# A change to a kernel

A Trainium2 kernel in raw Bass for eight cores. Each change is traced through the code before it is run; then its result is given, and at the end why.

## The reference

~~~python
import jax, jax.numpy as jnp
from jax import lax
import numpy as np
D_MODEL = 1024
BATCH = 8
SEQ = 4096
DEPTH = 1
MLSTM_HEADS = 4
MLSTM_DIM = D_MODEL
MLSTM_HEAD_DIM = MLSTM_DIM // MLSTM_HEADS
MLSTM_CHUNK = 64
CONV_WIDTH = 3
SGU_DIM = D_MODEL
SGU_GROUPS = 8
SGU_GROUP_DIM = SGU_DIM // SGU_GROUPS
SGU_CHUNK = 128
FF_DIM = 4 * D_MODEL
N_BRANCH = 2
N_GATE_ROWS = 4
F_BIAS_LO = 3.0
F_BIAS_HI = 6.0
EPS = 1e-6
IN_SIZES = (2 * MLSTM_DIM, MLSTM_DIM, MLSTM_DIM, SGU_DIM, SGU_DIM, N_BRANCH * D_MODEL, N_GATE_ROWS * MLSTM_HEADS)
D_IN = 2 * MLSTM_DIM + MLSTM_DIM + MLSTM_DIM + SGU_DIM + SGU_DIM + N_BRANCH * D_MODEL + N_GATE_ROWS * MLSTM_HEADS
kernel_name = 'hybrid_mlstm_sgu_block'
def rmsnorm(x, g):
    xf = x.astype(jnp.float32)
    y = xf * lax.rsqrt(jnp.mean(xf * xf, axis=-1, keepdims=True) + EPS)
    return (y * g.astype(jnp.float32)).astype(x.dtype)
def layernorm(x, g, b):
    xf = x.astype(jnp.float32)
    mu = jnp.mean(xf, axis=-1, keepdims=True)
    var = jnp.mean(jnp.square(xf - mu), axis=-1, keepdims=True)
    y = (xf - mu) * lax.rsqrt(var + EPS) * g.astype(jnp.float32) + b.astype(jnp.float32)
    return y.astype(x.dtype)
def modulate(h, shift, scale):
    return h * (1 + scale[:, None, :]) + shift[:, None, :]
def centred_conv(x, w, b):
    pad = CONV_WIDTH // 2
    S = x.shape[1]
    xp = jnp.pad(x, ((0, 0), (pad, pad), (0, 0)))
    y = b
    for j in range(CONV_WIDTH):
        y = y + xp[:, j:j + S, :] * w[j]
    return y
def mlstm_scan(q, k, v, li, lf):
    B, H, S, dk = q.shape
    dv = v.shape[-1]
    L = MLSTM_CHUNK
    NC = S // L
    def chunks(a):
        return jnp.moveaxis(a.reshape((B, H, NC, L) + a.shape[3:]), 2, 0)
    mask = jnp.tril(jnp.ones((L, L), dtype=bool))
    def step(carry, xs):
        C, n, m = carry
        qc, kc, vc, lic, lfc = xs
        b = jnp.cumsum(lfc, axis=-1)
        bL = b[..., -1]
        Dm = b[..., :, None] - b[..., None, :] + lic[..., None, :]
        Dm = jnp.where(mask, Dm, -jnp.inf)
        inter = b + m[..., None]
        m_t = jnp.maximum(inter, jnp.max(Dm, axis=-1))
        w_inter = jnp.exp(inter - m_t)
        P = jnp.exp(Dm - m_t[..., None]) * jnp.einsum('bhtd,bhsd->bhts', qc, kc)
        num = w_inter[..., None] * jnp.einsum('bhtd,bhde->bhte', qc, C) + jnp.einsum('bhts,bhse->bhte', P, vc)
        den = w_inter * jnp.einsum('bhtd,bhd->bht', qc, n) + jnp.sum(P, axis=-1)
        h = num / jnp.maximum(jnp.abs(den), jnp.exp(-m_t))[..., None]
        g = bL[..., None] - b + lic
        m_new = jnp.maximum(bL + m, jnp.max(g, axis=-1))
        wk = jnp.exp(g - m_new[..., None])[..., None] * kc
        decay = jnp.exp(bL + m - m_new)
        C_new = decay[..., None, None] * C + jnp.einsum('bhsd,bhse->bhde', wk, vc)
        n_new = decay[..., None] * n + jnp.sum(wk, axis=-2)
        return (C_new, n_new, m_new), h
    init = (jnp.zeros((B, H, dk, dv), jnp.float32),
            jnp.zeros((B, H, dk), jnp.float32),
            jnp.zeros((B, H), jnp.float32))
    _, hs = lax.scan(step, init, (chunks(q), chunks(k), chunks(v), chunks(li), chunks(lf)))
    return jnp.moveaxis(hs, 0, 2).reshape(B, H, S, dv)
def mlstm_bidirectional(q, k, v, gates):
    fwd = mlstm_scan(q, k, v, gates[0], jax.nn.log_sigmoid(gates[1]))
    flip = lambda a: jnp.flip(a, axis=2)
    bwd = mlstm_scan(flip(q), flip(k), flip(v), flip(gates[2]), flip(jax.nn.log_sigmoid(gates[3])))
    return fwd + flip(bwd)
def spatial_gating(u, v, ln_g, ln_b, w_s, b_s):
    B, S, _ = v.shape
    NC = S // SGU_CHUNK
    vn = layernorm(v, ln_g, ln_b).reshape(B, NC, SGU_CHUNK, SGU_GROUPS, SGU_GROUP_DIM)
    s = jnp.einsum('gpq,bnqgc->bnpgc', w_s, vn) + b_s.T[None, None, :, :, None]
    return u * s.reshape(B, S, SGU_DIM)
def hybrid_layer(x, mod, norm1_g, norm2_g, w_in, b_if, conv_w, conv_b, mh_g,
                 ln_v_g, ln_v_b, w_s, b_s, w_out, w1, w2):
    B, S, _ = x.shape
    H, dh = MLSTM_HEADS, MLSTM_HEAD_DIM
    sh1, sc1, g1, sh2, sc2, g2 = jnp.split(mod, 6, axis=-1)
    h = modulate(rmsnorm(x, norm1_g), sh1, sc1)
    z = h @ w_in
    cuts = []
    acc = 0
    for sz in IN_SIZES[:-1]:
        acc += sz
        cuts.append(acc)
    qk, v_a, o_a, u_b, v_b, mg_pre, if_pre = jnp.split(z, cuts, axis=-1)
    qk = jax.nn.silu(centred_conv(qk, conv_w, conv_b))
    q_a, k_a = jnp.split(qk, 2, axis=-1)
    def heads(a):
        return a.reshape(B, S, H, dh).transpose(0, 2, 1, 3).astype(jnp.float32)
    qh = heads(q_a) * (dh ** -0.5)
    kh = heads(k_a)
    vh = heads(v_a)
    gates = (if_pre.reshape(B, S, N_GATE_ROWS, H) + b_if).transpose(2, 0, 3, 1).astype(jnp.float32)
    hA = mlstm_bidirectional(qh, kh, vh, gates)
    hA = hA * lax.rsqrt(jnp.mean(hA * hA, axis=-1, keepdims=True) + EPS)
    hA = hA.transpose(0, 2, 1, 3).reshape(B, S, MLSTM_DIM) * mh_g.astype(jnp.float32)
    y_a = hA.astype(x.dtype) * jax.nn.sigmoid(o_a)
    y_b = spatial_gating(jax.nn.gelu(u_b, approximate=False), jax.nn.gelu(v_b, approximate=False),
                         ln_v_g, ln_v_b, w_s, b_s)
    gate_a, gate_b = jnp.split(jax.nn.sigmoid(mg_pre), 2, axis=-1)
    mix = gate_a * y_a + gate_b * y_b
    x = x + g1[:, None, :] * (mix @ w_out)
    h2 = modulate(rmsnorm(x, norm2_g), sh2, sc2)
    x = x + g2[:, None, :] * (jnp.square(jax.nn.relu(h2 @ w1)) @ w2)
    return x
def setup_inputs(seed: int = 0) -> dict:
    key = jax.random.key(seed)
    ks = jax.random.split(key, 20)
    D = D_MODEL
    H = MLSTM_HEADS
    nrm = jax.random.normal
    f32 = jnp.float32
    x = nrm(ks[0], (BATCH, SEQ, D), f32)
    c = nrm(ks[1], (BATCH, D), f32)
    w_ada = nrm(ks[2], (DEPTH, D, 6 * D), f32) * (0.5 * D ** -0.5)
    b_ada = 0.01 * nrm(ks[3], (DEPTH, 6 * D), f32)
    norm1_g = 1.0 + 0.01 * nrm(ks[4], (DEPTH, D), f32)
    norm2_g = 1.0 + 0.01 * nrm(ks[5], (DEPTH, D), f32)
    w_in = nrm(ks[6], (DEPTH, D, D_IN), f32) * D ** -0.5
    f_lin = jnp.linspace(F_BIAS_LO, F_BIAS_HI, H, dtype=f32)
    zeros_h = jnp.zeros((H,), f32)
    b_if = jnp.stack([zeros_h, f_lin, zeros_h, f_lin])[None] + 0.1 * nrm(ks[7], (DEPTH, N_GATE_ROWS, H), f32)
    conv_w = nrm(ks[8], (DEPTH, CONV_WIDTH, 2 * MLSTM_DIM), f32) * CONV_WIDTH ** -0.5
    conv_b = 0.01 * nrm(ks[9], (DEPTH, 2 * MLSTM_DIM), f32)
    mh_g = 1.0 + 0.01 * nrm(ks[10], (DEPTH, MLSTM_DIM), f32)
    ln_v_g = 1.0 + 0.01 * nrm(ks[11], (DEPTH, SGU_DIM), f32)
    ln_v_b = 0.01 * nrm(ks[12], (DEPTH, SGU_DIM), f32)
    w_s = nrm(ks[13], (DEPTH, SGU_GROUPS, SGU_CHUNK, SGU_CHUNK), f32) * SGU_CHUNK ** -0.5
    b_s = 1.0 + 0.1 * nrm(ks[14], (DEPTH, SGU_GROUPS, SGU_CHUNK), f32)
    w_out = nrm(ks[15], (DEPTH, D, D), f32) * D ** -0.5
    w1 = nrm(ks[16], (DEPTH, D, FF_DIM), f32) * D ** -0.5
    w2 = nrm(ks[17], (DEPTH, FF_DIM, D), f32) * FF_DIM ** -0.5
    normf_g = 1.0 + 0.01 * nrm(ks[18], (D,), f32)
    return {'x': x, 'c': c, 'w_ada': w_ada, 'b_ada': b_ada, 'norm1_g': norm1_g, 'norm2_g': norm2_g,
            'w_in': w_in, 'b_if': b_if, 'conv_w': conv_w, 'conv_b': conv_b, 'mh_g': mh_g,
            'ln_v_g': ln_v_g, 'ln_v_b': ln_v_b, 'w_s': w_s, 'b_s': b_s, 'w_out': w_out,
            'w1': w1, 'w2': w2, 'normf_g': normf_g}
def reference(x, c, w_ada, b_ada, norm1_g, norm2_g, w_in, b_if, conv_w, conv_b, mh_g,
              ln_v_g, ln_v_b, w_s, b_s, w_out, w1, w2, normf_g):
    c_act = jax.nn.silu(c)
    for l in range(DEPTH):
        mod = c_act @ w_ada[l] + b_ada[l]
        x = hybrid_layer(x, mod, norm1_g[l], norm2_g[l], w_in[l], b_if[l], conv_w[l], conv_b[l],
                         mh_g[l], ln_v_g[l], ln_v_b[l], w_s[l], b_s[l], w_out[l], w1[l], w2[l])
    return rmsnorm(x, normf_g)
~~~

## The kernel

This version passes the check below. Parts that the changes do not touch are left out, as marked.

~~~python
import numpy as np
import ml_dtypes
from contextlib import ExitStack
import concourse.bass as bass
import concourse.mybir as mybir
from concourse.bass_utils import run_bass_kernel_spmd
F32 = mybir.dt.float32
BF16 = mybir.dt.bfloat16
ALU = mybir.AluOpType
AF = mybir.ActivationFunctionType
D = 1024
S = 4096
# ... lines 13 to 15 left out
ARENA_WORDS = 52992
# ... lines 17 to 29 left out
class Op:
    __slots__ = ("eng", "fn", "deps", "gid", "seg", "signal", "dsem", "dval", "count", "occ", "lat",
                 "pos", "fin", "nrem", "succ", "rdy", "waits", "is_bar", "line", "soft", "_excl", "rank")
SYNC_LAT = 0.35
class Sched:
    def __init__(self):
        self.all = []
        self.res = {}
# ... lines 38 to 41 left out
    def R(self, *key):
        r = self.res.get(key)
        if r is None:
            r = Res(key)
            self.res[key] = r
        return r
    def op(self, eng, fn, reads=(), writes=(), dsem=None, occ=0.3, lat=None, pace=()):
        o = Op()
        o.eng = eng
        o.fn = fn
# ... lines 52 to 110 left out
    def alias(self, old, new):
        prev = []
        for key in old:
            r = self.R(*key)
            prev += ([r.lw] if r.lw is not None else []) + r.rd
        prev = list({o.gid: o for o in prev}.values())
        for key in new:
            r = self.R(*key)
            assert r.lw is None, key
            r.rd = list({o.gid: o for o in r.rd + prev}.values())
    def barrier(self):
        self.seg += 1
    def schedule(self):
# ... lines 124 to 126 left out
        for o in self.all:
            segs[o.seg].append(o)
        order = {e: [] for e in ENGS}
        for si, ops in enumerate(segs):
# ... lines 131 to 134 left out
            for o in ops:
                for d in o.deps:
                    d.succ.append(o)
# ... lines 138 to 147 left out
            while left:
                best = None
                for e in ENGS:
                    if ready[e]:
                        st = free[e]
                    elif pend[e]:
# ... lines 154 to 156 left out
                    if best is None or st < best[0]:
                        best = (st, e)
                st, e = best
# ... lines 160 to 168 left out
                seg_order[e].append(o)
# ... lines 170 to 181 left out
            bar.eng = "sp"; bar.fn = None; bar.gid = -1; bar.seg = si; bar.signal = False
            bar.dsem = None; bar.dval = 0; bar.count = 0; bar.is_bar = True
            bar.deps = [seg_order[e][-1] for e in ENGS if e != "sp" and seg_order[e]] + list(last_dma.values())
            seg_order["sp"].append(bar)
            if si + 1 < nseg:
                for e in ENGS:
                    if e != "sp":
                        b2 = Op()
                        b2.eng = e; b2.fn = None; b2.gid = -1; b2.seg = si; b2.signal = False
                        b2.dsem = None; b2.dval = 0; b2.count = 0; b2.is_bar = True
                        b2.deps = [bar]
                        seg_order[e].append(b2)
# ... lines 194 to 198 left out
        for e in ENGS:
            seen = {}
            for o in order[e]:
                need = {}
                for d in o.deps:
                    if d.gid in getattr(o, "soft", ()):
                        continue
                    if d.dsem is not None:
                        key, val = d.dsem, d.dval
                    else:
                        if d.eng == e and (e == "pe" or e == "sp" or d.gid in getattr(o, "soft", ())):
                            continue
                        key, val = d.eng, d.pos
                    if seen.get(key, -1) >= val:
                        continue
                    if key not in need or need[key][0] < val:
                        need[key] = (val, d)
                o.waits = []
                for key, (val, d) in need.items():
                    seen[key] = val
                    if d.dsem is None:
                        d.signal = True
                    o.waits.append(d)
# ... lines 222 to 228 left out
def build_program(debug=False):
    nc = bass.Bass("TRN2", target_bir_lowering=False)
    SCH = Sched()
    R = SCH.R
    def din(name, shape, dt=F32):
        return nc.dram_tensor(name, list(shape), dt, kind="ExternalInput").ap()
# ... lines 235 to 259 left out
    out = nc.dram_tensor("out", [S, D], F32, kind="ExternalOutput").ap()
    sk = "ExternalOutput" if debug else "Internal"
    mod_d = nc.dram_tensor("mod_d", [6 * D], F32, kind=sk).ap()
    mix_d = nc.dram_tensor("mix_d", [S, D], BF16, kind=sk).ap()
    hf_d = [nc.dram_tensor(f"hf{j}_d", [S, 256], F32, kind=sk).ap() for j in range(2)]
    wq_d = [nc.dram_tensor(f"wq{j}_d", [3, 128, 8, 256], BF16, kind=sk).ap() for j in range(4)]
    wg_d = [nc.dram_tensor(f"wg{j}_d", [128, 8, 512], BF16, kind=sk).ap() for j in range(4)]
    mixa_d = nc.dram_tensor("mixa_d", [S, D], BF16, kind=sk).ap()
    w1_d = nc.dram_tensor("w1_d", [8, 128, 8, 512], BF16, kind=sk).ap()
    w2_d = nc.dram_tensor("w2_d", [8, 128, 4, 1024], BF16, kind=sk).ap()
    wo_d = nc.dram_tensor("wo_d", [2, 128, 8, 512], BF16, kind=sk).ap()
    es = ExitStack()
    with es:
        arena = es.enter_context(nc.sbuf_tensor("arena", [128, ARENA_WORDS], F32))
        ps_all = es.enter_context(nc.psum_tensor("ps", [128, 4096], F32))[:, :]
        banks = [ps_all[:, i * 512:(i + 1) * 512] for i in range(8)]
        esem = {e: es.enter_context(nc.semaphore(f"sem_{e}")) for e in ENGS}
        nsem = [0]
        def new_dsem():
            nsem[0] += 1
            return DSem(es.enter_context(nc.semaphore(f"dsem{nsem[0]}")))
        ptr = [0]
        regions = []
        def alloc(shape, dt=F32, res=(), at=None):
# ... lines 284 to 293 left out
            keys = [k if isinstance(k, tuple) else (k,) for k in res]
# ... lines 295 to 299 left out
            regions.append((off, off + nb, keys))
            if old:
                SCH.alias(old, keys)
# ... lines 303 to 311 left out
        def PB(i):
            return R("bank", i)
# ... lines 314 to 318 left out
        def E(eng, fn, reads=(), writes=(), occ=0.3):
            return SCH.op(eng, fn, reads, writes, occ=occ)
        def DMA(q, o_ap, i_ap, reads, writes, sem, pace=(), **kw):
            if q == "pool" and sem is None:
                sem = new_dsem()
            nbytes = nfree(o_ap) * o_ap.shape[0] * (4 if o_ap.dtype == F32 else 2)
            return SCH.op(q, lambda e, o_ap=o_ap, i_ap=i_ap, kw=kw: e.dma_start(out=o_ap, in_=i_ap, **kw),
                          reads, writes, dsem=sem, pace=pace, occ=0.4 if q == "sp" else 0.9, lat=3.0 + nbytes / (280e3 if q == 'sp' else 100e3))
        def MMG(items, reads, writes, share=1):
            def fn(e, items=items):
                ins = None
                for (o_, l_, r_, st, sp) in items:
                    ins = e.matmul(o_, l_, r_, start=st, stop=sp)
                return ins
            t = 0.0
            for (o_, l_, r_, st, sp) in items:
                t += max(64, nfree(r_)) * 0.000417 * (4 if l_.dtype == F32 else 1) + 0.0025
            t /= share
            return SCH.op("pe", fn, reads, writes, occ=t, lat=t + 0.15)
        def TRG(items, reads, writes):
            def fn(e, items=items):
                ins = None
                for (o_, i_) in items:
                    ins = e.transpose(o_, i_, ident)
                return ins
            t = 0.065 * len(items)
            return SCH.op("pe", fn, reads, writes, occ=t, lat=t + 0.15)
        def ACTF(o_, i_, func, reads, writes, eng="act", **kw):
            t = 0.17 + nfree(o_) * 0.000833 + (0.19 if "accum_out" in kw else 0.0)
            t += 0.093 * sum(not isinstance(kw.get(n_, 1.0), float) for n_ in ("scale", "bias"))
            return SCH.op("act", lambda e, o_=o_, i_=i_, func=func, kw=kw: e.activation(o_, i_, func, **kw),
# ... lines 350 to 362 left out
        def STT(o_, a_, sc, b_, op0, op1, reads, writes):
            return E("dve", lambda e, o_=o_, a_=a_, sc=sc, b_=b_, op0=op0, op1=op1:
                     e.scalar_tensor_tensor(o_, a_, sc, b_, op0, op1), reads, writes, vcost("dve", o_))
# ... lines 366 to 375 left out
        cm = alloc([128, 640], res=[("const", 1), "consts"])
# ... lines 377 to 381 left out
        cB = alloc([128, 8], res=[("const", 0), "consts"])
        bifs = alloc([128, 512], res=[("const", 3), "consts"])[:, 0:16]
        cws = alloc([128, 48], res=[("const", 5), "consts"])
        cbs = alloc([128, 16], res=[("const", 6), "consts"])
        bss = alloc([128, 8], res=[("const", 4), "consts"])
        consts = [(cB, c_b), (cm, cmask), (ident, identb), (bifs, bifb[:, 0:16]), (bss, bsp), (cws, cwp), (cbs, cbp), (n2gs, n2gp)]
        SCH.consts = [R("const", n) for n in range(len(consts))]
        def load_const(n):
            DMA("sp", consts[n][0], consts[n][1], [], [R("const", n)], new_dsem())
# ... lines 391 to 394 left out
        for b in range(8):
            regions.append((hT_off + b * 8192, hT_off + (b + 1) * 8192, [("hT", 4 * b + j) for j in range(4)]))
# ... lines 397 to 427 left out
        xsem = [new_dsem() for _ in range(NXB)]
# ... lines 429 to 432 left out
        wasem = [new_dsem() for _ in range(8)]
        wad = [hT[:, j * 4096:(j + 1) * 4096].bitcast(F32) for j in (3, 4, 5, 6, 7, 2)] + [wst.rearrange("p a b -> p (a b)")[:, j * 2048:(j + 1) * 2048] for j in range(2)]
        b2sem = [new_dsem() for _ in range(4)]
        rowsem = [new_dsem() for _ in range(4)]
# ... lines 437 to 444 left out
        xsem.extend([new_dsem() for _ in range(2)])
        def load_x(i):
            b_, r_ = xbf(i)
            DMA("sp", b_, x[i * 128:(i + 1) * 128, :], [], r_, xsem[i if i < 5 else (i - 5) % 3])
        load_const(0)
        def ada_mm(kc):
            MMG([(banks[0][32 * j:32 * j + 1, 0:512], cact[:, kc:kc + 1], wad[wia[kc]][:, j * 512:(j + 1) * 512], kc == 0, kc == 7)
                 for j in range(4)], [R("cact"), R("wad", wia[kc])], [PB(0)], share=3)
        ACTF(cact, cB, AF.Silu, [R("const", 0)], [R("cact")])
        for kc in range(8):
# ... lines 455 to 457 left out
            DMA("sp", wad[wi], w_ada[kc * 128:(kc + 1) * 128, 0:2048], [], [R("wad", wi)], wasem[wi])
            if kc == 0:
                for j, src in enumerate((n1gb, lngb, lnbb)):
                    DMA("sp", gu[0][32 * j:32 * j + 1, :], src[0:1, :], [], [R("gu", 0, j % 2)] if j < 2 else [R("gr2")], rowsem[j])
                for j in range(4):
                    DMA("sp", bada[32 * j:32 * j + 1, :], b_ada[0:1, j * 512:(j + 1) * 512], [], [R("bada", j)], b2sem[j])
# ... lines 464 to 470 left out
        for j, dst, key in ((0, A1b, "A1b"), (1, lgs, "lgs"), (2, lbs, "lbs")):
            pr = slice(32 * j, 32 * j + 1)
            for hh in range(2):
                cs = slice(hh * 512, (hh + 1) * 512)
                MMG([(banks[5 + hh][:, 0:512], ones_e[pr, 0:128], gu[0][pr, cs], True, True)],
                    [R("gu", 0, j % 2) if j < 2 else R("gr2"), R("sg", 0, 0)], [PB(5 + hh)])
                ACTF(dst[:, cs], banks[5 + hh][:, :], AF.Copy, [PB(5 + hh)], [R(key)])
        for kc in range(1, 8):
            ada_mm(kc)
        def load_w(n):
            wi = (n + 1) % 5
            DMA("sp", wad[wi], w_vum[n // 4][:, (n % 4) * 2048:(n % 4 + 1) * 2048], [], [R("wad", wi)], wasem[wi])
# ... lines 483 to 489 left out
        for j in (2, 3, 0, 1):
            pr = slice(32 * j, 32 * j + 1)
            TT("dve", row[pr, :], banks[0][pr, :], bada[pr, :], ALU.add, [PB(0), R("bada", j)], [R("row", j)])
            MMG([(banks[1 + j][:, 0:512], ones_e[pr, 0:128], row[pr, :], True, True)], [R("row", j), R("sg", 0, 0)], [PB(1 + j)])
        for j in range(2):
            cs = slice(j * 512, (j + 1) * 512)
            ACTF(B1b[:, cs], banks[1 + j][:, :], AF.Copy, [PB(1 + j)], [R("B1b")])
            STT(A1b[:, cs], banks[3 + j][:, :], 1.0, A1b[:, cs], ALU.add, ALU.mult, [PB(3 + j), R("A1b")], [R("A1b")])
# ... lines 498 to 508 left out
        def norm1_a(i):
            b_, r_ = xbf(i)
            ACTF(junk, b_, AF.Square, r_, [R("junk"), R("ss", i)], accum_out=ss[:, i:i + 1])
            TS("dve", ss[:, 32 + i:33 + i], ss[:, i:i + 1], 1.0 / D, EPS, ALU.mult, ALU.add, [R("ss", i)], [R("ve", i)])
            RSTD(ss[:, 32 + i:33 + i], ss[:, i:i + 1], R("ve", i), R("rs", i))
        def norm1_b(i):
# ... lines 515 to 519 left out
            TT(e1, b_, b_, A1b, ALU.mult, r_ + [R("A1b")], r_)
# ... lines 521 to 527 left out
        mxb_sem = [new_dsem() for _ in range(5)]
        head_casts = []
        for kind, h in (("q", 0), ("g", 0), ("q", 1), ("q", 2), ("g", 1), ("q", 3), ("g", 2), ("g", 3)):
            for j in range(3 if kind == "q" else 2):
                gs_ = new_dsem()
                for m in range(4):
                    head_casts.append((kind, h, j, m, gs_))
        def cast_next(after):
            if not head_casts:
                return False
            kind, h, j, m, gs_ = head_casts.pop(0)
            if kind == "q":
# ... lines 540 to 544 left out
            DMA("pool", dst, src, [], [rr], gs_, pace=after)
            return True
        wst_sem = new_dsem()
        def mod_load(n):
            c0 = 2048 + n * 512
            DMA("sp", wst, w_ada[:, c0:c0 + 512].rearrange("(kc p) n -> p kc n", p=128), [R("ss", 7 + 3 * n)], [R("wst")], wst_sem)
            for j in range(4):
                DMA("sp", bada[32 * j:32 * j + 1, 0:128], b_ada[0:1, c0 + j * 128:c0 + (j + 1) * 128], [], [R("bada", j)], b2sem[j])
        def mod_part(n):
            c0 = 2048 + n * 512
            MMG([(banks[6][32 * j:32 * j + 1, 0:128], cact[:, kc:kc + 1], wst[:, kc, j * 128:(j + 1) * 128], kc == 0, kc == 7)
                 for kc in range(8) for j in range(4)], [R("cact"), R("wst")], [PB(6)], share=3)
            for j in range(4):
# ... lines 558 to 560 left out
                DMA("sp", mod_d[c0 + j * 128:c0 + (j + 1) * 128].rearrange("(o n) -> o n", o=1), row[pr, 0:128],
# ... lines 562 to 566 left out
        def p2_proj(i, gs=(2, 3, 0, 1, 4, 5)):
            for g in gs:
                MMG([(banks[g][:, 0:512], hTt(kc, i), wsgu4[:, g, kc, :],
                      kc == 0, kc == 7) for kc in range(8)], [RH(i)] + [R("wsgu", g, kc) for kc in range(8)], [PB(g)])
        def p2_gates(i):
            MMG([(banks[6][:, 0:16], hTt(kc, i), wg[:, kc, :], kc == 0, kc == 7)
# ... lines 573 to 575 left out
        SCH.alias([("wad", 6)], [("gu", 2, 0), ("gu", 2, 1), ("gu", 3, 0), ("gu", 3, 1)])
        SCH.alias([("wad", 7)], [("vn", 2), ("vn", 3), ("vn", 4)])
        gu += [xbuf[0][:, 0, :], xbuf[0][:, 1, :], wad[5][:, 0:1024]]
        gv.append(wad[5][:, 1024:2048])
# ... lines 580 to 602 left out
        def ln_v(i):
# ... lines 604 to 611 left out
            STT(gv[kv], gv[kv], st2[:, sb + 12:sb + 13], lgs, ALU.subtract, ALU.mult, rgv + [R("mv", i % 4), R("lgs")], rgv)
            STT(vn[k], gv[kv], st2[:, sb + 15:sb + 16], lbs, ALU.mult, ALU.add, rgv + [R("rs2", i % 4), R("lbs")], [R("vn", k)])
        def s_mix(i):
            k, kv, ks = bufs(i)
            for rnd in range(2):
                MMG([(banks[6][:, (g8 % 4) * 128:(g8 % 4 + 1) * 128], wss[:, g8, :], vn[k][:, g8 * 128:(g8 + 1) * 128],
                      True, True) for g8 in range(4 * rnd, 4 * rnd + 4)], [R("vn", k), R("wss")], [PB(6)])
                for g8 in range(4 * rnd, 4 * rnd + 4):
                    gs = slice(g8 * 128, (g8 + 1) * 128)
                    STT(gu[k][:, gs], banks[6][:, (g8 % 4) * 128:(g8 % 4 + 1) * 128], bh[:, g8:g8 + 1], gu[k][:, gs],
                        ALU.add, ALU.mult, [PB(6), R("bh"), R("gu", k, g8 // 4)], [R("gu", k, g8 // 4)])
        def y_out(i):
# ... lines 624 to 626 left out
            STT(vn[k], sg[ks], 1.0, gu[k], ALU.add, ALU.mult, ryb + rsg, [R("vn", k)])
            DMA("sp", mix_d[i * 128:(i + 1) * 128, :], vn[k], [R("vn", k)], [RM(i)], mxb_sem[k])
        def proj1(i, g, bk):
            MMG([(banks[bk][:, 0:512], hTt(kc, i), wsgu4[:, g, kc, :], kc == 0, kc == 7) for kc in range(8)],
                [RH(i)] + [R("wsgu", g, kc) for kc in range(8)], [PB(bk)])
# ... lines 632 to 645 left out
        DMA("pool", wss, wsT.rearrange("p (g q) -> p g q", g=8), [], [R("wss")], None, pace=[R("wsgu", 2, 6)])
        DMA("pool", wg.rearrange("p a b -> p (a b)"), w_gt, [], [R("wg")], None, pace=[R("wsgu", 2, 6)])
# ... lines 648 to 652 left out
        for i in range(TB):
# ... lines 654 to 664 left out
            if i == 1:
                TS("dve", wss, wss, 0.5, None, ALU.mult, None, [R("wss")], [R("wss")])
                TS("dve", bh, bss, 0.5, None, ALU.mult, None, [R("const", 4)], [R("bh")])
# ... lines 668 to 686 left out
        SCH.alias([("wad", kc) for kc in range(5)] + [("gu", 4, 0), ("gu", 4, 1), ("gv", 2, 0), ("gv", 2, 1)], [("hT", i) for i in range(8, 32)])
        SCH.alias([("gu", 2, 0), ("gu", 2, 1), ("gu", 3, 0), ("gu", 3, 1), ("vn", 2), ("vn", 3), ("vn", 4)], [("wst",)])
        load_const(1)
        gt = {}
        def gate_alloc():
            ptr[0] = base_a
            for nm in ("u", "s", "w"):
                t_ = alloc([128, 256], F32, [("gsc", nm, p_) for p_ in range(2)])
# ... lines 695 to 700 left out
        def gate_chain(p_, bk):
            t0, t1 = ((0, 28), (28, 32))[p_]
# ... lines 703 to 707 left out
            RGt = R("gates", p_)
            ps = banks[bk][:, :].rearrange("p (a x t y) -> p a x t y", a=2, x=2, y=4)
# ... lines 710 to 717 left out
            for j, m_ in enumerate((maskF, maskB)):
                MMG([(ps[:, 0, j, t0:t1, :], m_, sp_[:, j], True, True), (ps[:, 1, j, t0:t1, :], ones, sp_[:, j], True, True)],
                    [R("gtmp", "SP"), RC], [PB(bk)])
            for x_ in range(2):
                ACTF(cols(gt["s"])[:, x_], ps[:, 1, x_, t0:t1, :], AF.Exp, [PB(bk)], [R("gsc", "s", p_)], scale=-1.0)
                ACTF(cols(gt["w"])[:, x_], ps[:, 0, x_, t0:t1, :], AF.Exp, [PB(bk)], [R("gsc", "w", p_)])
                TT("dve", cols(gt["E"])[:, x_], ps[:, 0, x_, t0:t1, :], gcols(0)[:, x_], ALU.add, [PB(bk), RGt], [R("gtmp", "E")])
            for x_ in range(2):
                ACTF(cols(gt["u"])[:, x_], cols(gt["E"])[:, x_], AF.Exp, [R("gtmp", "E")], [R("gsc", "u", p_)])
            for x_ in range(2):
                TS("dve", cols(gt["u"])[:, x_], cols(gt["u"])[:, x_], 1.0 / 16.0, None, ALU.mult, None, [R("gsc", "u", p_)], [R("gsc", "u", p_)])
# ... lines 729 to 768 left out
        wqkv = [alloc([128, 8, 256], BF16, [("wqkv", p_)]) for p_ in range(3)]
# ... lines 770 to 782 left out
        wqkv_sem = [new_dsem() for _ in range(3)]
# ... lines 784 to 788 left out
        hfo_sem = [new_dsem() for _ in range(2)]
        hfi = [alloc([128, 256], F32, [("hfi", k)]) for k in range(3)]
        hfi_sem = [new_dsem() for _ in range(3)]
        y2 = [alloc([128, 256], F32, [("y2", k)]) for k in range(2)]
        mxo_sem = [new_dsem() for _ in range(2)]
        mhs = [alloc([128, 256], F32, [("mhs", k)]) for k in range(2)]
        mhs_sem = [new_dsem() for _ in range(2)]
# ... lines 796 to 798 left out
        wog_sem = new_dsem()
        for s_ in range(1, NS):
# ... lines 801 to 805 left out
        def load_qkv(h):
            for p_ in range(3):
                DMA("sp", wqkv[p_], wq_d[h][p_], [R("wq_d", h, p_, m) for m in range(4)], [R("wqkv", p_)], wqkv_sem[p_])
        def load_og(h):
            DMA("sp", wog, wg_d[h], [R("wg_d", h, j, m) for j in range(2) for m in range(4)], [R("wog")], wog_sem)
            DMA("sp", mhs[h % 2], mhgb[:, h * 256:(h + 1) * 256], [], [R("mhs", h % 2)], mhs_sem[h % 2])
        free_slots = list(range(NS))
        slot_of = {}
        BQ = [0, 1]
# ... lines 815 to 822 left out
        def halo_part(h, p_):
            bv = next_bv(h, 0)
            for c_ in range(2):
                MMG([(banks[bv][:, c_ * 14:(c_ + 1) * 14].rearrange("p (b n) -> p b n", b=7), wqkv[p_][:, kc, c_ * 128:(c_ + 1) * 128],
                      hT[:, 511 + kc * 512:511 + kc * 512 + 28672].rearrange("p (b n) -> p b n", n=4096)[:, :, 0:3586:3585], kc == 0, kc == 7)
                     for kc in range(8)], [RH(i) for i in range(NT)] + [R("wqkv", p_)], [PB(bv)])
            zz = banks[bv][:, 0:28].rearrange("p (c b n) -> p c b n", c=2, b=7)
            for c_ in range(2):
                ct = 2 * p_ + c_
                cti = conv_w(h, ct)
                TS("dve", halo[:, ct, 1:8, 0], zz[:, c_, :, 0], cws[:, cti * 3:cti * 3 + 1], None, ALU.mult, None,
                   [PB(bv), RC], [R("halo", ct)])
                TS("dve", halo[:, ct, 0:7, 1], zz[:, c_, :, 1], cws[:, cti * 3 + 2:cti * 3 + 3], None, ALU.mult, None,
                   [PB(bv), RC], [R("halo", ct)])
        def prep_qk(h, b, ct):
            sl = slot_of[(h, b)]
            bk = BQ[qctr[0] % 2]
# ... lines 840 to 844 left out
            z = banks[bk]
            MMG([(z[:, 0:512], wqkv[ct // 2][:, kc, (ct % 2) * 128:(ct % 2 + 1) * 128], hT4[:, b, kc, :], kc == 0, kc == 7)
                 for kc in range(8)], [RH(4 * b + j) for j in range(4)] + [R("wqkv", ct // 2)], [PB(bk)])
            ACTF(ac, z[:, 0:512], AF.Copy, [PB(bk), RC], [RA], scale=cws[:, cti * 3 + 1:cti * 3 + 2])
            STT(ac[:, 1:512], z[:, 0:511], cws[:, cti * 3:cti * 3 + 1], ac[:, 1:512], ALU.mult, ALU.add, [PB(bk), RA, RC], [RA])
            STT(ac[:, 0:511], z[:, 1:512], cws[:, cti * 3 + 2:cti * 3 + 3], ac[:, 0:511], ALU.mult, ALU.add, [PB(bk), RA, RC], [RA])
# ... lines 851 to 855 left out
        def prep_v(h, b, pr):
            bv = next_bv(h, b)
            sl = slot_of[(h, b)]
            for j in range(2):
                i = 4 * b + 2 * pr + j
                MMG([(banks[bv][:, j * 256:(j + 1) * 256], hTt(kc, i), wqkv[2][:, kc, :],
# ... lines 862 to 865 left out
            TT("dve", vS["F"][b % 2][:, 2 * pr:2 * pr + 2, 0:256], v3, uF2.unsqueeze(2).to_broadcast([128, 2, 256]), ALU.mult,
# ... lines 867 to 871 left out
        def prep_s(h, b):
# ... lines 873 to 880 left out
            MMG([(banks[bv][:, c_ * 128:(c_ + 1) * 128], kT[:, j, c_ * 128:(c_ + 1) * 128], qS[sl][:, j, c_ * 128:(c_ + 1) * 128],
                  j == 0, j == 1) for c_ in range(4) for j in range(2)], rk + [R("q", sl, 0), R("q", sl, 1)], [PB(bv)])
            s3 = banks[bv].rearrange("p (a b) -> p a b", a=4)
            for nm, k_, msk in (("F", b % 2, maskF), ("B", sl, maskB)):
                TT("dve", pS[nm][k_], s3, msk.unsqueeze(1).to_broadcast([128, 4, 128]), ALU.mult, [PB(bv), RC],
# ... lines 886 to 890 left out
        def prep_part(h, b, m):
# ... lines 892 to 898 left out
            elif m == 1:
# ... lines 900 to 903 left out
            elif m == 2:
# ... lines 905 to 909 left out
        def recur(dirn, h, i):
# ... lines 911 to 926 left out
            MMG(items, rq + [R("Cbf", dirn, p), R("P", dirn, k_), rv], [PB(nb)])
            if last:
                return
            MMG([(banks[BD + j][:, 0:257], ktS[sl][:, c_, j * 128:(j + 1) * 128], v, True, True) for j in range(2)],
# ... lines 931 to 935 left out
            else:
                pi = i - 1 if dirn == "F" else i + 1
                sp_ = gsc["s" + dirn][:, pi * 4 + h:pi * 4 + h + 1]
                STT(Chat[dirn], Chat[dirn], sp_, dC, ALU.mult, ALU.add, [RCh, R("gsc", "s", gpart(pi)), PB(BD), PB(BD + 1)], [RCh])
# ... lines 940 to 944 left out
            else:
                TS("pool", Cbf[dirn][p][:, :, 0:257], Chat[dirn], sc, 1.0, ALU.mult, ALU.mult, [RCh, R("gsc", "s", gpart(i))], [R("Cbf", dirn, p)])
        pctr = [0]
        def chunk_pair(hF, iF, hB, iB):
# ... lines 949 to 955 left out
            if hB is not None:
                bsl = slice(iB * 128, (iB + 1) * 128)
                k3 = t % 3
                DMA("sp", hfi[k3], hf_d[hB % 2][bsl, :], [RHF(hB, iB)], [R("hfi", k3)], hfi_sem[k3])
                recur("B", hB, iB)
                MMG([(banks[BOG][:, 0:512], hTt(kc, iB), wog[:, kc, :], kc == 0, kc == 7) for kc in range(8)],
# ... lines 962 to 964 left out
                TS("dve" if hF is None else "pool", tg[k2], tg[k2], 0.5, 0.5, ALU.mult, ALU.add, [RT], [RT])
                TT("pool", y2[k2], tg[k2][:, 0:256], tg[k2][:, 256:512], ALU.mult, [RT], [R("y2", k2)])
                TT("pool", y2[k2], y2[k2], mhs[hB % 2], ALU.mult, [R("y2", k2), R("mhs", hB % 2)], [R("y2", k2)])
# ... lines 968 to 975 left out
            elif aB is None:
# ... lines 977 to 984 left out
            STT(dn, den, -1.0, wvn, ALU.mult, ALU.max, rb + [R("gsc", "w", gpart(i_)) for i_ in (iF, iB) if i_ is not None], [RSM])
            STT(dn, den, 1.0, dn, ALU.mult, ALU.max, rb + [RSM], [RSM])
            E("dve", lambda e, o_=rd, i_=dn: e.reciprocal(o_, i_), [RSM], [RSM], 0.2)
            if hF is not None:
                fsl = slice(iF * 128, (iF + 1) * 128)
                ACTF(hfo[k2], banks[BN["F"]][:, 0:256], AF.Copy, [PB(BN["F"]), RSM], [R("hfo", k2)], scale=sml[:, so + 2:so + 3])
                DMA("sp", hf_d[hF % 2][fsl, :], hfo[k2], [R("hfo", k2)], [RHF(hF, iF)], hfo_sem[k2])
            if hB is not None:
                STT(hs[k2], banks[BN["B"]][:, 0:256], sml[:, so + 3:so + 4], hfi[k3], ALU.mult, ALU.add,
# ... lines 994 to 996 left out
                TS("pool", sml[:, so + 5:so + 6], sml[:, so + 4:so + 5], 1.0 / 256.0, EPS, ALU.mult, ALU.add, [RS2], [RS2])
                RSTD(sml[:, so + 5:so + 6], sml[:, so + 6:so + 7], RS2, RS2)
                STT(mxo[k2], hs[k2], sml[:, so + 6:so + 7], y2[k2], ALU.mult, ALU.mult,
                    [R("hs", k2), RS2, R("y2", k2)], [R("mxo", k2)])
                DMA("sp", mixa_d[bsl, hB * 256:(hB + 1) * 256], mxo[k2], [R("mxo", k2)], [R("mixa_d", iB, hB)], mxo_sem[k2])
        casts = []
        for j in range(2):
            for m in range(2):
                casts.append((wo_d[j][64 * m:64 * m + 64].rearrange("p a b -> p (a b)"), w_out[j][64 * m:64 * m + 64], R("wo_d", j, m)))
        for j in range(8):
            for m in range(2):
                casts.append((w1_d[j][64 * m:64 * m + 64].rearrange("p a b -> p (a b)"), w1[j][64 * m:64 * m + 64], R("w1_d", j, m)))
            for m in range(2):
                casts.append((w2_d[j][64 * m:64 * m + 64].rearrange("p a b -> p (a b)"), w2[j][64 * m:64 * m + 64], R("w2_d", j, m)))
# ... lines 1011 to 1014 left out
        for hF in range(5):
            if 1 < hF:
                load_og(hF - 1)
            for k in range(8):
                nxt = hF * 8 + k + 1
                for m in range(4):
# ... lines 1021 to 1025 left out
                    if not cast_next(pace) and pctr[0] % 2 and casts:
                        dst, src, rr = casts.pop(0)
                        DMA("pool", dst, src, [], [rr], None, pace=pace)
                if hF > 0:
                    free_slots.append(slot_of[(hF - 1, 7 - k)])
# ... lines 1031 to 1033 left out
        when = [9] * (ARENA_WORDS // 8)
        def freed(keys, t):
            for r in regions:
                if r[2] and all(k in keys for k in r[2]):
                    for u in range(r[0] // 32, r[1] // 32):
                        when[u] = t
        now = {("wqkv", p_) for p_ in range(3)} | {("kT", k, j) for k in range(2) for j in range(2)} | {("acc", k) for k in range(3)}
        now |= {("v", "F", k, j) for k in range(2) for j in range(2)} | {("P", "F", k) for k in range(2)}
        now |= {("Chat", "F"), ("Cbf", "F", 0), ("Cbf", "F", 1), ("hfo", 0), ("hfo", 1)} | {("halo", c_) for c_ in range(4)}
        for s_ in range(NS):
            now |= {("q", s_, 0), ("q", s_, 1), ("kt", s_), ("v", "B", s_, 0), ("v", "B", s_, 1), ("P", "B", s_)}
        freed(now, 0)
        for k in range(8):
            s_ = slot_of[(3, 7 - k)]
            freed({("q", s_, 0), ("q", s_, 1), ("kt", s_), ("v", "B", s_, 0), ("v", "B", s_, 1), ("P", "B", s_)}, k + 1)
# ... lines 1049 to 1054 stand in the diff
                n *= q
            nu = (n * (4 if dt == F32 else 2) + 31) // 32
            best = None
            for o_ in range(base_ffn // 32, len(when) - nu + 1):
                m = max(when[o_:o_ + nu])
                if m < 99 and (best is None or m < best[0]):
                    best = (m, o_)
# ... lines 1062 to 1067 stand in the diff
        xg, h2T = [None, None], [None, None]
        w1s, w2s = [None] * 8, [None] * 8
        def place_w1(c, parts):
            w = 8 // parts
            pieces_ = [place([128, w, 512], BF16, [("w1s", c, m)]) for m in range(parts)]
            w1s[c] = [(pieces_[kc // w], kc % w, kc // w) for kc in range(8)]
            w1p[c] = pieces_
        def place_w2(c, parts):
            w = 4 // parts
            pieces_ = [place([128, w, 1024], BF16, [("w2s", c, m)]) for m in range(parts)]
            w2s[c] = [(pieces_[f // w], f % w, f // w) for f in range(4)]
            w2p[c] = pieces_
        w1p, w2p = [None] * 8, [None] * 8
        mxi = [place([128, D], BF16, [("mxi", s_)]) for s_ in range(2)]
        h2t = place([128, D], BF16, ["h2t"])
        xg[KG0] = [place([128, D], F32, [("xg", KG0, s_)]) for s_ in range(2)]
        mT = place([128, 8, 256], BF16, [("mT", s_) for s_ in range(2)])
        wos = [place([128, 8, 512], BF16, [("wos", hh)]) for hh in range(2)]
        g1s = place([128, D], F32, ["g1s"])
        tf = [place([128, D], F32, [("tf", s_, hh) for hh in range(2)]) for s_ in range(2)]
        h2T[KG0] = place([128, 8, 256], BF16, [("h2T", KG0, s_, kc) for s_ in range(2) for kc in range(8)])
# ... lines 1089 to 1101 stand in the diff
        place_w2(7, 4)
        place_w1(7, 4)
        xg_sem = [[new_dsem() for _ in range(2)] for _ in range(2)]
        mxi_sem = [new_dsem() for _ in range(2)]
        mai_sem = new_dsem()
        ob_sem = [new_dsem() for _ in range(2)]
        gsem = [new_dsem() for _ in range(5)]
        wosem = [new_dsem() for _ in range(2)]
        out_ops = []
        def load_group(g):
            kg = g % 2
            for s_ in range(2):
                i = 2 * g + s_
                ts_ = slice(i * 128, (i + 1) * 128)
                DMA("sp", mxi[s_], mix_d[ts_, :], [RM(i)], [R("mxi", s_)], mxi_sem[s_])
                DMA("sp", h2t, mixa_d[ts_, :], [R("mixa_d", i, hh_) for hh_ in range(4)], [R("h2t")], mai_sem)
                DMA("sp", xg[kg][s_], x[ts_, :], [], [R("xg", kg, s_)], xg_sem[kg][s_])
# ... lines 1119 to 1124 left out
        def mix_out(g, s_, hh):
            cs = slice(hh * 512, (hh + 1) * 512)
            MMG([(banks[2][:, 0:512], mT[:, kc, s_ * 128:(s_ + 1) * 128], wos[hh][:, kc, :], kc == 0, kc == 7)
                 for kc in range(8)], [R("mT", s_), R("wos", hh)], [PB(2)])
            TT("dve", tf[s_][:, cs], banks[2][:, :], g1s[:, cs], ALU.mult, [PB(2), R("g1s")], [R("tf", s_, hh)])
        def resid(g, s_):
# ... lines 1131 to 1135 left out
            TS("dve", sm4[:, so + 1:so + 2], sm4[:, so:so + 1], 1.0 / D, EPS, ALU.mult, ALU.add, [R("s4", so)], [R("v4", so)])
            RSTD(sm4[:, so + 1:so + 2], sm4[:, so + 2:so + 3], R("v4", so), R("r4", so))
            TS("dve", h2t, xg[kg][s_], sm4[:, so + 2:so + 3], None, ALU.mult, None, [RX, R("r4", so)], [R("h2t")])
        def h2_tr(g, s_):
            kg = g % 2
            TRG([(bank_bf(2)[:, kc * 128:(kc + 1) * 128], h2t[:, kc * 128:(kc + 1) * 128]) for kc in range(8)],
                [R("h2t"), RC], [PB(2)])
        def h2_ev(g, s_, kcs):
            kg = g % 2
            for kc in kcs:
                o_, i_ = h2T[kg][:, kc, s_ * 128:(s_ + 1) * 128], bank_bf(2)[:, kc * 128:(kc + 1) * 128]
                if kc < 4:
                    ACTF(o_, i_, AF.Identity, [PB(2), R("A2p"), R("B2p")], [R("h2T", kg, s_, kc)],
                         scale=A2p[:, kc:kc + 1], bias=B2p[:, kc:kc + 1])
                else:
                    TS("dve", o_, i_, A2p[:, kc:kc + 1], B2p[:, kc:kc + 1], ALU.mult, ALU.add,
# ... lines 1152 to 1173 stand in the diff
                cs = slice(hh * 512, (hh + 1) * 512)
                TT("dve", tf[0][:, cs], banks[4 + hh][:, :], g2s[:, cs], ALU.mult, [PB(4 + hh), R("g2s")], [R("tf", 0, hh)])
                ACTF(tf[1][:, cs], banks[6 + hh][:, :], AF.Copy, [PB(6 + hh)], [R("tf", 1, hh)])
        def final(g):
            kg = g % 2
            for s_ in range(2):
                i = 2 * g + s_
                ts_ = slice(i * 128, (i + 1) * 128)
                so = (i % 32) * 8
                RX = R("xg", kg, s_)
                rt = [R("tf", s_, 0), R("tf", s_, 1)]
                if s_ == 1:
                    TT("pool", tf[1], tf[1], g2s, ALU.mult, rt + [R("g2s")], rt)
                TT("pool", xg[kg][s_], tf[s_], xg[kg][s_], ALU.add, rt + [RX], [RX])
                ACTF(tf[s_], xg[kg][s_], AF.Square, [RX], rt + [R("s5", so)], accum_out=sm4[:, so + 3:so + 4])
                TS("dve", sm4[:, so + 4:so + 5], sm4[:, so + 3:so + 4], 1.0 / D, EPS, ALU.mult, ALU.add, [R("s5", so)], [R("v5", so)])
                RSTD(sm4[:, so + 4:so + 5], sm4[:, so + 5:so + 6], R("v5", so), R("r5", so))
                STT(tf[s_], xg[kg][s_], sm4[:, so + 5:so + 6], nfs, ALU.mult, ALU.mult,
                    [RX, R("r5", so), R("nfs")], rt)
                out_ops.append(DMA("sp", out[ts_, :], tf[s_], rt, [R("out", i)], ob_sem[s_]))
        def final_last(g, s_):
# ... lines 1195 to 1199 left out
            for hh, cs in enumerate(hv):
                TT("dve", tf[s_][:, cs], banks[4 + 2 * s_ + hh][:, :], g2s[:, cs], ALU.mult, [PB(4 + 2 * s_ + hh), R("g2s")], [R("tf", s_, hh)])
# ... lines 1202 to 1204 left out
            TS("dve", sm4[:, so + 6:so + 7], sm4[:, so + 3:so + 4], sm4[:, so + 4:so + 5], 1.0 / D, ALU.add, ALU.mult,
               [R("s5", so, 0), R("s5", so, 1)], [R("v5", so)])
            TS("dve", sm4[:, so + 6:so + 7], sm4[:, so + 6:so + 7], EPS, None, ALU.add, None, [R("v5", so)], [R("v5", so)])
            RSTD(sm4[:, so + 6:so + 7], sm4[:, so + 5:so + 6], R("v5", so), R("r5", so))
            for hh, cs in enumerate(hv):
                STT(tf[s_][:, cs], X[:, cs], sm4[:, so + 5:so + 6], nfs[:, cs], ALU.mult, ALU.mult,
                    [R("xl", s_, hh), R("r5", so), R("nfs")], [R("tf", s_, hh)])
                out_ops.append(DMA("sp", out[i * 128:(i + 1) * 128, cs], tf[s_][:, cs], [R("tf", s_, hh)], [R("out", i, hh)], (ob_sem, mxi_sem)[hh][s_]))
        g0 = order_g[0]
        load_group(g0)
        DMA("sp", wos[0], wo_d[0], [R("wo_d", 0, m) for m in range(2)], [R("wos", 0)], wosem[0])
        DMA("sp", wos[1], wo_d[1], [R("wo_d", 1, m) for m in range(2)], [R("wos", 1)], wosem[1])
        DMA("sp", g1s, mod_d[2048:3072].partition_broadcast(128), RMOD(0), [R("g1s")], gsem[0])
        DMA("sp", A2p, mod_d[4096:5120].rearrange("(c p) -> p c", p=128), RMOD(4), [R("A2p")], gsem[1],
            allow_slow_non_contiguous=True)
# ... lines 1220 to 1232 stand in the diff
            st = {1: [lambda: load_group(g)], 6: [lambda: mix_tr(g, 0)], 8: [lambda: mix_tr(g, 1)],
                  10: [lambda: mix_out(g, 0, 0)], 11: [lambda: mix_out(g, 0, 1)],
                  12: [lambda: resid(g, 0), lambda: mix_out(g, 1, 0)], 13: [lambda: mix_out(g, 1, 1)],
                  17: [lambda: h2_tr(g, 0), lambda: resid(g, 1)], 23: [lambda: h2_tr(g, 1)]}
            for s_ in range(2):
                for kc in range(0, 8, 2):
                    st.setdefault(17 + 6 * s_ + kc // 2, []).append(lambda s_=s_, kc=kc: h2_ev(g, s_, [kc, kc + 1]))
            return st
        mix_tr(g0, 0)
        mix_tr(g0, 1)
        mix_out(g0, 0, 0)
        mix_out(g0, 0, 1)
        resid(g0, 0)
        mix_out(g0, 1, 0)
        mix_out(g0, 1, 1)
        h2_tr(g0, 0)
        h2_ev(g0, 0, range(8))
# ... lines 1250 to 1262 stand in the diff
                if nx is not None or ft < 29:
                    ffn2(g, ft)
                elif ft == 31:
                    for s_ in range(2):
# ... lines 1267 to 1272 stand in the diff
                    fn()
            if nx is not None:
                evac(g)
        return finish(nc, SCH, esem, out_ops)
def finish(nc, SCH, esem, out_ops):
    order = SCH.schedule()
    def replay(e, h):
        for o in order[e]:
            for d in o.waits:
                if d.dsem is not None:
                    h.wait_ge(d.dsem.handle, d.dval)
                else:
                    h.wait_ge(esem[d.eng], d.count)
            if o.fn is None:
# ... lines 1287 to 1289 left out
            ins = o.fn(h)
            if o.dsem is not None:
                ins.then_inc(o.dsem.handle, 16)
            elif o.signal:
# ... lines 1294 to 1353 left out
def kernel(**inputs):
# ... lines 1355 to 1357 left out
    res = run_bass_kernel_spmd(nc, in_maps, core_ids=list(range(8)))
    return np.stack([np.asarray(r["out"], dtype=np.float32) for r in res.results], axis=0)
~~~

## The check

Each version is built for the chip and then run in the instruction-level simulator with its race detector on. The run must end, and the outputs must be finite and agree with the reference within bounds. A version can fail by a data race, a semaphore race, a deadlock, NaN or inf, wrong values, a read of memory that it has not written, or a refusal by the build. The simulator fills memory that was never written with NaN and refuses most reads of bytes that still belong to an earlier tile.

## Change 1, to the kernel above

~~~diff
--- before.py
+++ after.py
@@ -1049,6 +1049,12 @@
             freed({("hT", 4 * (7 - k) + j) for j in range(4)}, k + 1)
         for u in range(base_ffn // 32):
             when[u] = 99
+        placed, prange, late = [], {}, []
+        def late_load(key, fn):
+            if set(prange[key]) & set(fTu):
+                late.append((key, fn))
+            else:
+                fn()
         def place(shape, dt, res):
             n = 1
             for q in shape[1:]:
@@ -1062,6 +1068,8 @@
             assert best is not None, ("no room", shape)
             for u in range(best[1], best[1] + nu):
                 when[u] = 99
+            placed.append(range(best[1], best[1] + nu))
+            prange[res[0]] = placed[-1]
             return alloc(shape, dt, res, at=best[1] * 32)
         NG = S // 256
         KG0 = (NG - 1) % 2
@@ -1089,13 +1097,22 @@
         place_w1(0, 1)
         sq4 = [place([128, 256], F32, [("sq4", k)]) for k in range(3)]
         fT = [place([128, 256], BF16, [("fT", k)]) for k in range(4)]
+        place_w1(1, 1)
+        FD = 16
+        fTx = place([128, FD - 4, 256], BF16, [("fT", k) for k in range(4, FD)])
+        fTu = placed[-1]
+        place_w1(2, 1)
+        place_w1(3, 1)
         place_w2(0, 1)
         xg[1 - KG0] = [place([128, D], F32, [("xg", 1 - KG0, s_)]) for s_ in range(2)]
         h2T[1 - KG0] = place([128, 8, 256], BF16, [("h2T", 1 - KG0, s_, kc) for s_ in range(2) for kc in range(8)])
         for c in range(1, 6):
-            place_w1(c, 1)
+            if c > 3:
+                place_w1(c, 1)
             place_w2(c, 1)
         place_w1(6, 1)
+        for u in fTu:
+            when[u] = 50
         g2s = place([128, D], F32, ["g2s"])
         nfs = place([128, D], F32, ["nfs"])
         place_w2(6, 4)
@@ -1152,22 +1169,25 @@
                        [PB(2), R("A2p"), R("B2p")], [R("h2T", kg, s_, kc)])
         fctr = [0]
         order_g = list(range(NG - 1, -1, -1))
+        fTs = fT + [fTx[:, k, :] for k in range(FD - 4)]
+        def fring(g, ft):
+            return ft if g == order_g[0] and ft < FD else ft % 4
         def ffn1(g, ft):
             c3 = fctr[0] % 3
-            bk = (0, 1, 3)[c3] if fctr[0] >= 4 else fctr[0] % 2
+            bk = (0, 1, 3)[c3] if fctr[0] >= FD else fctr[0] % 2
             fctr[0] += 1
-            b4 = ft % 4
+            b4 = fring(g, ft)
             kg = g % 2
             MMG([(banks[bk][:, 0:256], w1s[ft // 4][kc][0][:, w1s[ft // 4][kc][1], (ft % 4) * 128:(ft % 4 + 1) * 128], h2T[kg][:, kc, :], kc == 0, kc == 7)
                  for kc in range(8)], [R("h2T", kg, s_, kc) for s_ in range(2) for kc in range(8)] + [R("w1s", ft // 4, m) for m in range(len(w1p[ft // 4]))], [PB(bk)])
             ACTF(sq4[c3], banks[bk][:, 0:256], AF.Square, [PB(bk)], [R("sq4", c3)])
-            STT(fT[b4], banks[bk][:, 0:256], 0.0, sq4[c3], ALU.is_gt, ALU.mult, [PB(bk), R("sq4", c3)], [R("fT", b4)])
+            STT(fTs[b4], banks[bk][:, 0:256], 0.0, sq4[c3], ALU.is_gt, ALU.mult, [PB(bk), R("sq4", c3)], [R("fT", b4)])
         def ffn2(g, ft, ss_=(0, 1)):
-            bk = ft % 4
+            bk = fring(g, ft)
             for s_ in ss_:
                 for hh in range(2):
                     ob_ = 4 + s_ * 2 + hh
-                    MMG([(banks[ob_][:, 0:512], fT[bk][:, s_ * 128:(s_ + 1) * 128], w2s[ft // 4][ft % 4][0][:, w2s[ft // 4][ft % 4][1], hh * 512:(hh + 1) * 512],
+                    MMG([(banks[ob_][:, 0:512], fTs[bk][:, s_ * 128:(s_ + 1) * 128], w2s[ft // 4][ft % 4][0][:, w2s[ft // 4][ft % 4][1], hh * 512:(hh + 1) * 512],
                           ft == 0, ft == 31)], [R("fT", bk), R("w2s", ft // 4, w2s[ft // 4][ft % 4][2])], [PB(ob_)])
         def evac(g):
             for hh in range(2):
@@ -1220,13 +1240,16 @@
         DMA("sp", B2p, mod_d[3072:4096].rearrange("(c p) -> p c", p=128), RMOD(2), [R("B2p")], gsem[2],
             allow_slow_non_contiguous=True)
         STT(A2p, A2p, 1.0, n2gs, ALU.add, ALU.mult, [R("A2p"), RC], [R("A2p")])
-        for c in range(8):
+        def load_w1(c):
             for m, p_ in enumerate(w1p[c]):
                 w = 8 // len(w1p[c])
-                DMA("sp", p_, w1_d[c][:, m * w:(m + 1) * w, :], [R("w1_d", c, m_) for m_ in range(2)], [R("w1s", c, m)], new_dsem())
+                late_load(("w1s", c, m), lambda m=m, p_=p_, w=w, sem=new_dsem(): DMA("sp", p_, w1_d[c][:, m * w:(m + 1) * w, :], [R("w1_d", c, m_) for m_ in range(2)], [R("w1s", c, m)], sem))
+        def load_w2(c):
             for m, p_ in enumerate(w2p[c]):
                 w = 4 // len(w2p[c])
-                DMA("sp", p_, w2_d[c][:, m * w:(m + 1) * w, :], [R("w2_d", c, m_) for m_ in range(2)], [R("w2s", c, m)], new_dsem())
+                late_load(("w2s", c, m), lambda m=m, p_=p_, w=w, sem=new_dsem(): DMA("sp", p_, w2_d[c][:, m * w:(m + 1) * w, :], [R("w2_d", c, m_) for m_ in range(2)], [R("w2s", c, m)], sem))
+        for kind, c in [(1, 0), (1, 1), (1, 2), (1, 3), (2, 0), (2, 1), (2, 2), (1, 4), (2, 3), (1, 5), (2, 4), (1, 6), (2, 5), (1, 7), (2, 6), (2, 7)]:
+            (load_w1 if kind == 1 else load_w2)(c)
         DMA("sp", g2s, mod_d[5120:6144].partition_broadcast(128), RMOD(6), [R("g2s")], gsem[3])
         DMA("sp", nfs, nfgb, [], [R("nfs")], gsem[4])
         def p4_steps(g):
@@ -1250,13 +1273,16 @@
         resid(g0, 1)
         h2_tr(g0, 1)
         h2_ev(g0, 1, range(8))
-        ffn1(g0, 0)
-        ffn1(g0, 1)
+        LA = 8
+        for ft in range(LA):
+            ffn1(g0, ft)
         for n, g in enumerate(order_g):
             nx = order_g[n + 1] if n + 1 < NG else None
             steps = p4_steps(nx) if nx is not None else {}
             for ft in range(32):
-                if ft + 2 < 32:
+                if n == 0 and ft + 2 < LA:
+                    pass
+                elif ft + 2 < 32:
                     ffn1(g, ft + 2)
                 elif nx is not None:
                     ffn1(nx, ft - 30)
@@ -1267,6 +1293,10 @@
                         for f_ in (29, 30, 31):
                             ffn2(g, f_, (s_,))
                         final_last(g, s_)
+                if n == 0 and ft == FD - 1:
+                    for key, fn in late:
+                        SCH.alias([("fT", k) for k in range(4, FD)], [key])
+                        fn()
                 if ft == 1 and n > 0:
                     final(order_g[n - 1])
                 for fn in steps.get(ft, []):
~~~

### Trace

1. The hunks in order.
 - Hunk 1 adds `placed`, `prange`, `late` and `late_load`.
 - Hunk 2 makes `place` record its unit range under `res[0]`.
 - Hunk 3 reorders SBUF placement: `place_w1(1..3)` moves earlier, a 6 KiB tile `fTx` takes keys `("fT", 4..15)`, and its units `fTu` are later reopened with `when[u] = 50`.
 - Hunk 4 gives the first group a 16-slot `fT` ring and moves the start of the three-bank rotation from `fctr` 4 to `FD`.
 - Hunk 5 reorders the weight loads and routes them through `late_load`.
 - Hunk 6 emits 8 `ffn1` calls before the loop and skips those repeated inside it.
 - Hunk 7 emits the late loads after `ffn2(g, 15)` of the first group.

2. Does every `ffn1` run exactly once for the first group? Before the loop, ft 0..7 run. Inside it, `n == 0 and ft + 2 < LA` passes for ft 0..5. At ft = 6 `ffn1(g, 8)` runs, at ft = 15 `ffn1(g, 17)`, at ft = 29 `ffn1(g, 31)`, and at ft = 30 and 31 `ffn1(nx, 0)` and `ffn1(nx, 1)`. For n = 1, ft = 0 emits `ffn1(g, 2)`. There is no gap and no repeat.

3. Is a ring slot overwritten, in emission order, before its reader? For `order_g[0]`, ft 0..15 use slots 0..15. `ffn1(16)` is emitted at loop ft = 14 into slot 0, whose reader `ffn2(0)` was emitted at ft = 0. `ffn1(17)` writes slot 1 at ft = 15, and `ffn2(1)` came at ft = 1. `ffn1(20)` writes slot 0 at ft = 18, after `ffn2(16)`. `ffn1(nx, 0)` at ft = 30 writes slot 0, after `ffn2(28)`. In the last group, ft 29, 30 and 31 stay in slots 1, 2 and 3 until the `ft == 31` branch, and nothing else is written. Writer and reader both use `fring(g, ft)` and name `R("fT", …)` with the same number, so the tracked dependency covers the real bytes.

4. Do the slots match the views? `fTs` has 4 + 12 = 16 entries. `fTs[4]` is `fTx[:, 0, :]` and `fTs[15]` is `fTx[:, 11, :]`, while the keys of `fTx` are `("fT", 4)` to `("fT", 15)`. Each view is [128, 256] BF16. It is an SBUF output for the vector instruction and the SBUF stationary operand for the matmul, the same kinds as the original `fT`, and the 128-column slices `s_ * 128` stay inside it. Every slot is written by `ffn1` before `ffn2` reads it.

5. PSUM: the first 16 `ffn1` calls use banks 0 and 1 alternately, and from `fctr` = 16 the bank is `(0, 1, 3)[c3]`. Call 15 uses bank 1, call 16 has c3 = 1 and also bank 1, and call 17 has bank 3. Could the consecutive use of bank 1 let TensorE collide with the readers? The matmul writes `PB(bk)` and both readers list `PB(bk)`, so the new matmul waits for them. The vector read follows the scalar read through `R("sq4", c3)`, so those two do not meet in the bank either. The Trainium skill's PSUM page makes any overlap of two engines in one bank and quadrant an error, and these edges prevent it. `sq4` rotates over 3 buffers by `c3`, also tracked.

6. Accumulation in banks 4..7 is untouched: `ft == 0` sets start and `ft == 31` sets stop. `ffn1` never writes those banks, so a longer lookahead cannot clear their written bits.

7. Does a late lambda capture a wrong index? `m`, `p_`, `w` and `sem` are defaults. `c` is the parameter of that call of `load_w1` or `load_w2`, so each closure has its own `c`. The pair list holds w1 0..7 and w2 0..7 once each. Each piece still has its own semaphore, made when the lambda is built; a delayed load shares no counter.

8. Which tiles can lie over `fTx`? While its units are 99, none can. After `when[u] = 50`, these are placed: `g2s`, `nfs`, four pieces of `w2(6)`, four of `w2(7)` and four of `w1(7)`. The weight pieces pass `late_load`. Their keys, such as `("w2s", 6, 0)`, equal `res[0]` in `prange`, so the intersection test sees them.

9. Are the late loads ordered after the use of `fTx`? At n = 0, ft = 15, the last reader of slot 15, `ffn2(g, 15)`, has been emitted. Then `SCH.alias([("fT", k) …], [key])` collects each key's last writer and readers into the weight key's reader list, and `fn()` writes that key. Its DMA therefore waits for the TensorE reads as well as the DVE writes. `assert r.lw is None` holds, since that key has never been loaded. The alias appends to `r.rd`, so the older edges to attention buffers from `alloc` remain.

10. Does any consumer precede the late load? `w2(6)` is first read at ft = 24, `w1(7)` by `ffn1(g, 28)` at ft = 26, and `w2(7)` at ft = 28. All are emitted after ft = 15, so they depend on the load. Slots 4..15 are never used again, as `fring` gives ft % 4 from then on.

11. `g2s` and `nfs` bypass `late_load`. If either lay in `fTu`, its DMA would be unordered with `fTx`. `place` minimises the maximum `when`, and ordinary free units hold at most 9, so 50 is chosen only if no other 4 KiB run exists. The tiles placed from `g2s` on total 4 + 4 + 8 + 8 + 8 = 32 KiB. If the old layout just held them, about 26 KiB outside `fTu` remains free at this point. Two 4 KiB runs are likely in that, though fragmentation cannot be proved away because `base_ffn` and several allocations are left out.

12. Can placement fail? The FFN tiles listed sum to 203 KiB: 50 up to `h2T[KG0]`, 13 for w1(0), `sq4` and `fT`, 20 for w2(0) and the second `xg` and `h2T`, 80 for c = 1..5, 8 for w1(6), and 32 more. That is 207872 bytes. The arena is 52992 × 4 = 211968, so 4096 bytes remain for everything below `base_ffn`, for small tiles not printed and for slack. The exact start is not printed. `fTx` adds no permanent demand, as its 6 KiB is exactly three 2 KiB pieces and all final pieces have that size. Only the changed fragmentation could hit `("no room", shape)`.

13. Deadlock by reordered loads? The late DMA depends on `ffn2` up to 15, and the `ffn2` and `ffn1` that need it come later. The edges follow emission order, and the scheduler places an operation after its dependencies, so SP's queue has no cycle. The earlier w1 loads still read `R("w1_d", c, m_)`, written by the earlier casts.

14. Weighing: the riskiest new access is the weight DMA into bytes of `fTx`. It is closed by `SCH.alias([("fT", k) for k in range(4, FD)], [key])` after `ffn2(g, 15)`. What remains is the unseen layout: first `g2s` or `nfs` inside `fTu` (a race), then a packing refusal. Neither follows from printed lines, so the forecast is a pass.

Verdict before the run: it passes the check (chance of passing: 85 in 100).

### Result

The version passed the check.

## Why change 1 passed

A near version gave wrong values:

~~~text
output 0 (8, 4096, 1024): relative error 1.393e+00 (under 2e-2 is asked for); farthest at (2, 1559, 728): -14.429431915283203 for 2.4959449768066406
~~~

From that version to this one:

~~~diff
--- before.py
+++ after.py
@@ -1050,5 +1050,10 @@
         for u in range(base_ffn // 32):
             when[u] = 99
-        placed = []
+        placed, prange, late = [], {}, []
+        def late_load(key, fn):
+            if set(prange[key]) & set(fTu):
+                late.append((key, fn))
+            else:
+                fn()
         def place(shape, dt, res):
             n = 1
@@ -1065,4 +1070,5 @@
                 when[u] = 99
             placed.append(range(best[1], best[1] + nu))
+            prange[res[0]] = placed[-1]
             return alloc(shape, dt, res, at=best[1] * 32)
         NG = S // 256
@@ -1238,9 +1244,9 @@
             for m, p_ in enumerate(w1p[c]):
                 w = 8 // len(w1p[c])
-                DMA("sp", p_, w1_d[c][:, m * w:(m + 1) * w, :], [R("w1_d", c, m_) for m_ in range(2)], [R("w1s", c, m)], new_dsem())
+                late_load(("w1s", c, m), lambda m=m, p_=p_, w=w, sem=new_dsem(): DMA("sp", p_, w1_d[c][:, m * w:(m + 1) * w, :], [R("w1_d", c, m_) for m_ in range(2)], [R("w1s", c, m)], sem))
         def load_w2(c):
             for m, p_ in enumerate(w2p[c]):
                 w = 4 // len(w2p[c])
-                DMA("sp", p_, w2_d[c][:, m * w:(m + 1) * w, :], [R("w2_d", c, m_) for m_ in range(2)], [R("w2s", c, m)], new_dsem())
+                late_load(("w2s", c, m), lambda m=m, p_=p_, w=w, sem=new_dsem(): DMA("sp", p_, w2_d[c][:, m * w:(m + 1) * w, :], [R("w2_d", c, m_) for m_ in range(2)], [R("w2s", c, m)], sem))
         for kind, c in [(1, 0), (1, 1), (1, 2), (1, 3), (2, 0), (2, 1), (2, 2), (1, 4), (2, 3), (1, 5), (2, 4), (1, 6), (2, 5), (1, 7), (2, 6), (2, 7)]:
             (load_w1 if kind == 1 else load_w2)(c)
@@ -1288,4 +1294,8 @@
                             ffn2(g, f_, (s_,))
                         final_last(g, s_)
+                if n == 0 and ft == FD - 1:
+                    for key, fn in late:
+                        SCH.alias([("fT", k) for k in range(4, FD)], [key])
+                        fn()
                 if ft == 1 and n > 0:
                     final(order_g[n - 1])
~~~

Change 1 puts the extra ring `fTx`, keys `("fT", 4)` to `("fT", 15)`, on bytes that `when[u] = 50` later offers to weight pieces. It could most easily have broken there. When those pieces are placed, no `ffn1` or `ffn2` has been emitted, so aliasing at allocation can give no edge to the ring's use.

The passing version holds back each load whose units meet `fTu`. After `ffn2(g, 15)` it runs `SCH.alias([("fT", k) for k in range(4, FD)], [key])` and then `fn()`, so the DMA waits for the ring's last writers and readers. From then on `fring` returns only 0 to 3.

The near version issued the same DMAs at once, before any `ffn1` was emitted. No tracked edge put them after the `STT` writes to `fTs[4]` to `fTs[15]`. Likely the first group's activations overwrote weights that are loaded only once, so every later group multiplied by them too. That fits the relative error of 1.393e+00, with the farthest point at row 1559, outside the first group. The message names no buffer.

The deciding rule comes from the code: edges follow keys, and two keys on the same bytes get an edge only by `SCH.alias` after the old uses are emitted or by operations that link the two keys.

On a chip. No chip run of this version is shown, and a pass in the simulator leaves that open.

The trace in hindsight. Step 9 decided it: the alias after `ffn2(g, 15)` collects readers as well as writers. Steps 8 and 10 complete it, with matching `prange` keys and first reads at ft = 24, 26 and 28. Recounted: 203 KiB is 207872 bytes, the arena is 211968, and 4096 remain. Step 11 rested on unseen layout, and the pass makes `g2s` or `nfs` inside `fTu` unlikely; step 12's doubt about `("no room", shape)` is settled. Steps 9 and 13 also leaned on left-out parts of `alloc` and `schedule`.

To carry over. When a buffer's bytes are reused by a once-loaded tile under another key, check that the alias and the load are emitted after the buffer's last use, and that the load still precedes its first reader.
